# A change to a kernel

A Trainium2 kernel in raw Bass. Each change is traced through the code before it is run; then its result is given, and at the end why.

## The inputs

From the reference program:

~~~python
D_MODEL = 1024
BATCH = 1
SEQ = 512
DEPTH = 2
GRID_W = 64
CTX_LEN = 256
N_MIXERS = 2
NORM_EPS = 1e-6
MLA_HEADS = 8
QK_NOPE = 128
QK_ROPE = 64
V_DIM = 128
Q_LORA = 256
KV_LORA = 128
MLA_WIDTH = MLA_HEADS * V_DIM
MLA_IN_WIDTH = Q_LORA + KV_LORA + QK_ROPE + MLA_WIDTH
ROPE_AXIS_DIM = QK_ROPE // 2
ROPE_THETA = 10000.0
Q_BLOCK = 128
FOURIER_WIDTH = D_MODEL
FOURIER_GROUPS = 8
FOURIER_GROUP_DIM = FOURIER_WIDTH // FOURIER_GROUPS
N_MLA_LAYERS = (DEPTH + 1) // 2
N_FOURIER_LAYERS = DEPTH // 2
ADA_STD = 0.5 * D_MODEL ** -0.5
DEPTH_2 = 1
MOBA_HEADS = 8
MOBA_HEAD_DIM = 64
MOBA_BLOCK = 256
MOBA_TOPK = 3
MOBA_Q_CHUNK = 32
GLA_HEADS = 4
GLA_DK = D_MODEL // 2 // GLA_HEADS
GLA_DV = D_MODEL // GLA_HEADS
GLA_GATE_RANK = 16
GLA_GATE_TAU = 16.0
GLA_CHUNK = 64
T5_BUCKETS = 32
T5_MAX_DIST = 128
D_FF = 4 * D_MODEL
EPS = 1e-6
MOBA_WIDTH = MOBA_HEADS * MOBA_HEAD_DIM
GLA_K_WIDTH = GLA_HEADS * GLA_DK
GLA_V_WIDTH = GLA_HEADS * GLA_DV
D_IN = sum(IN_SPLIT_SIZES)
def setup_inputs(seed=0):
    out = dict(first_inputs(seed))
    for name, value in second_inputs(seed + 1).items():
        if name != "x":
            out[name + "_2"] = value
    return out
def setup_inputs(seed=0):
    import zlib
    import numpy as np
    out = dict(_drawn_inputs(seed))
    spreads = {}
    factors = {'ctx': 7.263,
     'norm_g': 8.0,
     'b_ada': 3.451,
     'mla_g_qa': 8.0,
     'mla_g_kva': 8.0,
     'moba_q_norm_g_2': 8.0,
     'moba_k_norm_g_2': 8.0,
     'gla_gate_bias_2': 4.037,
     'gla_out_norm_g_2': 3.493,
     't5_bias_2': 3.232}
    for name, (base, spread) in spreads.items():
        noise = np.random.default_rng([zlib.crc32(name.encode()), seed]).standard_normal(out[name].shape)
        drawn = base * np.exp(spread * noise) if base else spread * noise
        out[name] = jnp.asarray(drawn.astype(out[name].dtype))
    for name, factor in factors.items():
        out[name] = (out[name] * factor).astype(out[name].dtype)
    return out
~~~

## The kernel

This version passes the check below. Parts that the changes do not touch are left out, as marked.

~~~python
import math
from contextlib import ExitStack
import numpy as np
import concourse.bass as bass
from concourse import mybir
P = 128
T = 512
TC = 256
TK = T + TC
D = 1024
KC = D // P
TT = T // P
# ... lines 13 to 16 left out
ROPE = 64
# ... lines 18 to 35 left out
A0, G1, HD, MO, FG, FZ, FO, MV, MQ, GM, BM, GK, GO, GG, BG, WO, FF = (
# ... lines 37 to 80 left out
        self.sem, self.base, self.k = sem, 0, 0
# ... lines 82 to 90 left out
def build(nc, d):
# ... lines 92 to 96 left out
    with ctx:
        KB = 1024
        BASE = 16512
        def at(name, kb, shape, dt=f32):
            return nc.alloc_sbuf_tensor_at(name, shape, dt, offset=BASE + int(kb * KB))
        def sem(name):
            return ctx.enter_context(nc.semaphore(name))
        HT = at("residual", 0, [P, KC, T])
        UH = at("u_hi", 16, [P, KC, T], f32r)
        UL = at("u_lo", 32, [P, KC, T], f32r)
        RAW = at("w_raw", 48, [P, 2, KC * P])
        WH = at("w_hi", 56, [P, 4, KC * P], f32r)
        WL = at("w_lo", 72, [P, 4, KC * P], f32r)
        YH = at("y_hi", 88, [P, KC, T], f32r)
        YL = at("y_lo", 104, [P, KC, T], f32r)
        SG = at("gated", 120, [P, KC, T])
# ... lines 113 to 131 left out
        SQ = at("squares", 160, [P, 2, T])
        E = at("stage", 164, [P, 2, T])
        UCH = at("uc_hi", 88, [P, KC, TC], f32r)
        UCL = at("uc_lo", 96, [P, KC, TC], f32r)
# ... lines 136 to 141 left out
        CTOK = at("ctx_tok", 174, [P, TC // P, D])
# ... lines 143 to 147 left out
        CK = at("ckv", 140, [P, TK])
        KP = at("kp", 143, [ROPE, TK])
        RQ = at("cq_rstd", 146, [P, T])
        RKV = at("ckv_rstd", 148, [P, TK])
# ... lines 152 to 161 stand in the diff
        PA = at("probs", 112, [P, 2, TK])
        DFH, DFL = at("dft_tok_hi", 168, [P, 8, HALF], f32r), at("dft_tok_lo", 176, [P, 8, HALF], f32r)
        CDH, CDL = at("dft_dim_hi", 184, [P, 2 * GROUP], f32r), at("dft_dim_lo", 185, [P, 2 * GROUP], f32r)
# ... lines 165 to 194 left out
        PB = ctx.enter_context(nc.psum_tensor("psum", [P, 8 * T], f32))
        def bank(b, n=T, o=0):
            return PB[:, b * T + o:b * T + o + n]
        def kv_bank(c):
            return bank(4 + 2 * (c % 2) + c // 4, DV, (c // 2) % 2 * DV)
        def f(ap):
            return ap.bitcast(f32)
# ... lines 202 to 204 left out
        tile_done = sem("tile_done")
# ... lines 206 to 231 left out
        a_ss = sem("a0_sums")
        a_sqrt = sem("a0_sqrt")
        a_n = sem("a0_normed")
# ... lines 235 to 241 stand in the diff
        norm = {k: sem(f"norm_{k}") for k in ("h", "sq", "acc", "ss", "sqrt", "rstd", "e", "hi", "lo")}
        def so_far(n, k):
            return {"h": KC, "sq": KC, "acc": KC + 2, "ss": 1, "sqrt": 1, "rstd": 1}[k] * n if k not in ("e", "hi", "lo") else KC * max(n - 1, 0)
# ... lines 245 to 274 left out
        OUT = at("out_rows", 16, [P, TT, D])
        block = ctx.enter_context(nc.Block())
        def raw_count(t0, i, j, per=4):
# ... lines 278 to 283 stand in the diff
            sp.dma_start(XTOK[:], d["x"].rearrange("(m p) n -> p m n", p=P)).then_inc(s_x, 16)
            sp.dma_start(HONES[:], d["head_ones"]).then_inc(s_const, 16)
            sp.dma_start(CMASK[:], d["chunk_causal"]).then_inc(s_mask, 16)
# ... lines 287 to 327 left out
            for r in range(8):
                if r == 1:
                    sp.wait_ge(tile_done, 4)
# ... lines 331 to 338 left out
            def head_weights(i):
                for j in range(4):
                    sp.wait_ge(lo_done, tile_no(HD - 1, i, j))
# ... lines 342 to 351 left out
            sp.wait_ge(o_lo, HEADS)
# ... lines 353 to 370 left out
            sp.wait_ge(o_lo, HEADS + MH)
# ... lines 372 to 399 left out
        def _(pool):
# ... lines 401 to 450 left out
            with pool.Fori(0, 2) as i:
# ... lines 452 to 455 left out
                for j in range(4):
                    pool.wait_ge(o_lo, 4 * i + (HEADS + j + 1))
# ... lines 458 to 496 left out
        def _(act):
            def split_hi(t0, i, j, per=4):
                act.wait_ge(raw_full[j % 2], raw_count(t0, i, j, per))
                act.activation(WH[:, j, :], RAW[:, j % 2, :], ACT.Copy).then_inc(hi_done, 1)
# ... lines 501 to 514 left out
            act.activation(RSC[:, 0:6], RSC[:, 0:6], ACT.Sqrt, scale=1.0 / D, bias=EPST[:]).then_inc(row_ss, 1)
# ... lines 516 to 523 left out
            for n in range(2 * KC):
                c, lat = n % KC, n < KC
                act.wait_ge(u0_e, n + 1)
                act.activation(UH[:, c, :] if lat else UCH[:, c, :], E[:, n % 2, 0:T if lat else TC], ACT.Copy).then_inc(u0_hi, 1)
            for j in range(4):
                act.wait_ge(tile_done, j + 1)
                if j < 2:
                    act.activation(CQ[:, j, :], bank(j), ACT.Copy).then_inc(a_raw, 1)
                    act.activation(SQ[:, j, :], bank(j), ACT.Square).then_inc(a_sq, 1)
                elif j == 2:
                    act.wait_ge(a_ss, 2)
                    act.activation(CK[:, 0:TC], bank(4, TC), ACT.Copy)
                    act.activation(SQ[:, 1, 0:TC], bank(4, TC), ACT.Square).then_inc(a_sq, 1)
                    act.activation(SQ[:, 0, :], bank(2), ACT.Square).then_inc(a_sq, 1)
                    act.activation(CK[:, TC:TK], bank(2), ACT.Copy).then_inc(a_raw, 1)
                else:
                    act.wait_ge(a_n, 1)
                    act.activation(KP[:, 0:TC], bank(5, TC)[0:ROPE, :], ACT.Copy).then_inc(a_raw, 1)
                split_hi(G1, None, j)
            act.wait_ge(a_ss, 2)
            act.activation(RQ[:], bank(6), ACT.Sqrt, scale=1.0 / QL, bias=EPST[:]).then_inc(a_sqrt, 1)
            act.wait_ge(a_ss, 4)
            act.activation(RKV[:, 0:TC], bank(4, TC, TC), ACT.Sqrt, scale=1.0 / KVL, bias=EPST[:])
            act.activation(RKV[:, TC:TK], bank(7), ACT.Sqrt, scale=1.0 / KVL, bias=EPST[:]).then_inc(a_sqrt, 1)
# ... lines 548 to 552 left out
            act.activation(CKH[:], CK[:], ACT.Copy).then_inc(a_hi, 1)
            with act.Fori(0, 2) as i:
                for j in range(4):
                    act.wait_ge(tile_done, tile_no(G1 + 1, i, j))
                    act.activation(SG[:, 4 * i + j, :], bank(j), ACT.Silu).then_inc(sg1, 1)
                    split_hi(G1 + 4, i, j)
# ... lines 559 to 580 stand in the diff
                    act.activation(PA[:, q % 2, :], PB[:, (4 + 2 * (q % 2)) * T:(4 + 2 * (q % 2)) * T + TK], ACT.Exp, scale=MLA_SCALE,
                                   bias=NMAX[:, q % 2:q % 2 + 1], accum_out=PSUM_[:, q % 2:q % 2 + 1]).then_inc(s_exp, 1)
                def turned(j, q):
                    n = 16 * i + (4 * j + q)
# ... lines 585 to 614 stand in the diff
                        c = 4 * i + j
                        act.wait_ge(norm["h"], so_far(n, "h") + c + 1)
                        act.wait_ge(norm["acc"], so_far(n, "acc") + c + 1)
                        act.activation(SQ[:, j % 2, :], HT[:, c, :], ACT.Square).then_inc(norm["sq"], 1)
                        split_hi(t0 + 4, i, j)
            def root(n, b):
                act.wait_ge(norm["ss"], so_far(n, "ss") + 1)
                act.activation(RS[:], bank(b), ACT.Sqrt, scale=1.0 / D, bias=EPST[:]).then_inc(norm["sqrt"], 1)
            square_steps(0, MO)
            root(0, 4)
            for c in range(KC):
                act.wait_ge(norm["e"], so_far(0, "e") + c + 1)
                act.activation(UH[:, c, :], E[:, c % 2, :], ACT.Identity, bias=ADAL[1][:, c:c + 1]).then_inc(norm["hi"], 1)
# ... lines 628 to 630 left out
            with act.Fori(0, 2) as i:
                for j in range(4):
                    act.wait_ge(tile_done, tile_no(FG + 1, i, j))
                    act.activation(SG[:, 4 * i + j, :], bank(j), ACT.Silu).then_inc(sg1, 1)
                    split_hi(FG + 4, i, j)
            with act.Fori(0, 2) as i:
                def z_in(j):
                    act.wait_ge(tile_done, tile_no(FZ + 1, i, j))
# ... lines 639 to 641 left out
                    split_hi(FZ + 4, i, j)
# ... lines 643 to 664 left out
            for c in range(KC):
                act.wait_ge(norm["h"], so_far(2, "h") + c + 1)
                act.wait_ge(norm["acc"], so_far(2, "acc") + c + 1)
                act.activation(SQ[:, c % 2, :], HT[:, c, :], ACT.Square).then_inc(norm["sq"], 1)
            root(2, 5)
            def u_hi(n):
                for c in range(KC):
                    act.wait_ge(norm["e"], so_far(n, "e") + c + 1)
                    act.activation(UH[:, c, :], E[:, c % 2, :], ACT.Copy).then_inc(norm["hi"], 1)
            u_hi(2)
            for m in range(TT):
                act.wait_ge(tile_done, MV + m + 1)
# ... lines 677 to 679 left out
            with act.Fori(0, 2) as i:
                def sq(j):
                    act.wait_ge(tile_done, tile_no(MQ + 1, i, j))
                    if j >= 2:
                        act.wait_ge(q_ss, 4 * i + (j - 1))
                    act.activation(SQ[:, j % 2, :], bank(j), ACT.Square).then_inc(q_sq, 1)
                def rt(j):
# ... lines 687 to 689 left out
                    act.activation(RQS[:, j % 2, :], bank(4 + j % 2), ACT.Sqrt, scale=1.0 / MD, bias=EPST[:]).then_inc(q_rt, 1)
# ... lines 691 to 701 left out
                def exps(m, q):
                    act.wait_ge(s_max, 16 * i + (M0 + 4 * m + q + 1))
                    w = (q + 1) * P
                    act.activation(MP[:, q % 2, 0:w], MP[:, q % 2, 0:w], ACT.Exp, bias=NMAX[:, q % 2:q % 2 + 1],
                                   accum_out=PSUM_[:, q % 2:q % 2 + 1]).then_inc(s_exp, 1)
# ... lines 707 to 710 left out
                for m in range(4):
# ... lines 712 to 720 left out
                    act.wait_ge(o_mm, 4 * i + (HEADS + m + 1))
                    act.activation(YH[rows, 2 * i + m // 2, :], bank(m)[rows, :], ACT.Copy).then_inc(o_hi, 1)
                    split_hi(MQ + 4, i, m)
            with act.Fori(0, 2) as i:
                for j in range(4):
                    act.wait_ge(tile_done, tile_no(GM + 1, i, j))
                    act.activation(MX[:, 4 * i + j, :], bank(j), ACT.Sigmoid).then_inc(gm_s, 1)
                    split_hi(GM + 4, i, j)
            for j in range(4):
                act.wait_ge(tile_done, BM + j + 1)
# ... lines 731 to 783 left out
            with act.Fori(0, 2) as i:
                for j in range(4):
                    act.wait_ge(tile_done, tile_no(GG + 1, i, j))
                    act.activation(SG[:, 4 * i + j, :], bank(j), ACT.Sigmoid).then_inc(gg_s, 1)
                    split_hi(GG + 4, i, j)
            with act.Fori(0, 2) as i:
                for j in range(4):
                    c = 4 * i + j
                    act.wait_ge(tile_done, tile_no(BG + 1, i, j))
                    split_hi(BG + 4, i, j)
                    act.wait_ge(x_e, c + 1)
                    act.activation(UH[:, c, :], E[:, j % 2, :], ACT.Copy).then_inc(x_hi, 1)
# ... lines 796 to 798 left out
            def quarter(i):
                t0 = FF + 48 * (i is None)
                at8 = lambda k: 24 + k if i is None else 8 * i + k
                for b in range(8):
                    j = b % 4
                    act.wait_ge(tile_done, tile_no(t0 + (b // 4) * 4 + 1, i, j, 16))
# ... lines 805 to 811 left out
                for b in range(8 if i is not None else 4):
                    j = b % 4
                    act.wait_ge(tile_done, tile_no(t0 + 8 + (b // 4) * 4 + 1, i, j, 16))
# ... lines 815 to 822 left out
        def _(v):
# ... lines 824 to 838 left out
            for m in range(TT):
                v.tensor_scalar(XTOK[:, m, :], XTOK[:, m, :], RSC[:, m:m + 1], None, ALU.mult).then_inc(x_scaled, 1)
            for m in range(TC // P):
                v.tensor_scalar(CTOK[:, m, :], CTOK[:, m, :], RSC[:, TT + m:TT + m + 1], None, ALU.mult).then_inc(x_scaled, 1)
# ... lines 843 to 853 left out
            for n in range(2 * KC + 1):
                if n < 2 * KC:
# ... lines 856 to 860 left out
                    v.tensor_scalar(E[:, n % 2, 0:T if lat else TC], bank(c % 4) if lat else bank(4 + c % 2, TC),
                                    mul[:, c:c + 1], add[:, c:c + 1], ALU.mult, ALU.add).then_inc(u0_e, 1)
                if n >= 1:
# ... lines 864 to 867 left out
                    v.tensor_tensor(lo[:, c, :], E[:, m % 2, 0:T if lat else TC], f(hi[:, c, :]), ALU.subtract).then_inc(u0_lo, 1)
            swap = [16 + x for x in range(16)] + list(range(16))
            def rotate(out, src, tmp):
                v.tensor_tensor(out, src, COS[:], ALU.mult)
                link(v.stream_shuffle(tmp, src, swap))
                link(v.tensor_tensor(tmp, tmp, SIN[:], ALU.mult))
                return v.tensor_tensor(out, out, tmp, ALU.add)
            link(v.tensor_scalar(QGAIN[:], COLS[:, ROW["q_norm"]:ROW["q_norm"] + 1], MD ** -0.5, None, ALU.mult))
            v.wait_ge(s_rope, 32)
            v.wait_ge(tile_done, 4)
            rotate(KP[:, TC:TK], bank(3)[0:ROPE, :], E[0:ROPE, 0, :]).then_inc(a_n, 1)
# ... lines 879 to 881 left out
            v.scalar_tensor_tensor(CQ[:, 0, :], CQ[:, 0, :], COLS[:, gq:gq + 1], RQ[:], ALU.mult, ALU.mult)
            v.scalar_tensor_tensor(CQ[:, 1, :], CQ[:, 1, :], COLS[:, gq + 1:gq + 2], RQ[:], ALU.mult, ALU.mult).then_inc(a_n, 1)
            v.wait_ge(a_sqrt, 2)
            link(v.reciprocal(RKV[:], RKV[:]))
            v.scalar_tensor_tensor(CK[:], CK[:], COLS[:, gk:gk + 1], RKV[:], ALU.mult, ALU.mult).then_inc(a_n, 1)
            for n, (lo, hi, src) in enumerate(((KPL, KPH, KP), (CQL, CQH, CQ), (CKL, CKH, CK))):
                v.wait_ge(a_hi, n + 1)
                v.tensor_tensor(lo[:], src[:], f(hi[:]), ALU.subtract).then_inc(a_lo, 1)
            for r in range(8):
# ... lines 891 to 894 left out
                link(v.tensor_scalar(acc, w[:, 0, :], CACT[:, 0, 0:1], None, ALU.mult))
                for k in range(1, KC):
                    ins = v.scalar_tensor_tensor(acc, w[:, k, :], CACT[:, k, 0:1], acc, ALU.mult, ALU.add)
# ... lines 898 to 902 left out
            v.tensor_tensor(ADAL[0][:, 16:24], mod[:, 0:8, 0], COLS[:, b0 + 16:b0 + 24], ALU.add)
            link(v.tensor_tensor(ADAL[1][:], mod[:, 8:32, 0], COLS[:, b0 + 24:b0 + 48], ALU.add))
            link(v.scalar_tensor_tensor(MULL[1][:], ADAL[1][:, 8:16], 1.0, COLS[:, g0 + 8:g0 + 16], ALU.add, ALU.mult))
# ... lines 906 to 929 stand in the diff
                    link(v.reciprocal(PSUM_[:, 2 + par:3 + par], PSUM_[:, par:par + 1]))
                    v.tensor_scalar(PA[:, par, :], PA[:, par, :], PSUM_[:, 2 + par:3 + par], None, ALU.mult).then_inc(s_scaled, 1)
                def turned(j, q):
                    n = 16 * i + (4 * j + q)
                    v.wait_ge(t_hi, n + 1)
                    v.tensor_tensor(PTL[:, :, q * P:(q + 1) * P], PB[:, 2 * T:2 * T + TK].rearrange("p (k n) -> p k n", n=P),
                                    f(PTH[:, :, q * P:(q + 1) * P]), ALU.subtract).then_inc(t_lo, 1)
                def top(j, q):
                    n, par = 16 * i + (4 * j + q), q % 2
# ... lines 939 to 973 stand in the diff
                    for j in range(4):
                        c = 4 * i + j
                        v.wait_ge(tile_done, tile_no(t0 + 1, i, j))
                        v.scalar_tensor_tensor(HT[:, c, :], bank(j), gate[:, bass.ds(4 * i + (16 + j), 1)], HT[:, c, :], ALU.mult, ALU.add)\
# ... lines 978 to 984 left out
            for c in range(KC + 1):
                if c < KC:
                    if c >= 2:
                        v.wait_ge(norm["lo"], so_far(0, "lo") + c - 1)
                    v.scalar_tensor_tensor(E[:, c % 2, :], HT[:, c, :], MULL[1][:, c:c + 1], RS[:], ALU.mult, ALU.mult).then_inc(norm["e"], 1)
                if c >= 1:
                    m = c - 1
                    v.wait_ge(norm["hi"], so_far(0, "hi") + c)
                    v.scalar_tensor_tensor(UL[:, m, :], E[:, m % 2, :], ADAL[1][:, m:m + 1], f(UH[:, m, :]), ALU.add, ALU.subtract)\
                        .then_inc(norm["lo"], 1)
            v.wait_ge(df_hi, 1)
            v.tensor_tensor(CDL[:], CDR[:], f(CDH[:]), ALU.subtract).then_inc(df_lo, 1)
            v.wait_ge(df_hi, 2)
            v.tensor_tensor(DFL[:], DFR[:], f(DFH[:]), ALU.subtract).then_inc(df_lo, 1)
            with v.Fori(0, 2) as i:
                def z_in(j):
# ... lines 1001 to 1004 left out
                    v.tensor_tensor(ZF[:, j % 2, HALF:T], ZR[:, j % 2, 0:HALF], ZR[:, j % 2, HALF:T], ALU.subtract).then_inc(z_fold, 1)
                    v.wait_ge(z_hi, 4 * i + (j + 1))
                    v.tensor_tensor(ZL[:, j % 2, :], ZF[:, j % 2, :], f(ZH[:, j % 2, :]), ALU.subtract).then_inc(z_lo, 1)
                def a_in(j):
                    v.wait_ge(d_hi, 4 * i + (j + 1))
                    v.tensor_tensor(AL[:, j % 2, :], PB[:, 4 * T:6 * T], f(AH[:, j % 2, :]), ALU.subtract).then_inc(d_lo, 1)
                def y_in(j):
# ... lines 1012 to 1015 left out
                    v.tensor_tensor(E[:, j % 2, :].rearrange(two, two=2), bank(6 + j % 2).rearrange("p (two t) -> p two t", two=2),
                                    SG[:, 4 * i + j, :].rearrange(two, two=2), ALU.mult).then_inc(f_e, 1)
                    v.wait_ge(f_hi, 4 * i + (j + 1))
                    v.tensor_tensor(YL[:, 4 * i + j, :], E[:, j % 2, :], f(YH[:, 4 * i + j, :]), ALU.subtract).then_inc(f_lo, 1)
# ... lines 1020 to 1034 left out
            for c in range(KC):
                v.scalar_tensor_tensor(HT[:, c, :], HT[:, c, :], COLS[:, fg + c:fg + c + 1], RS[:], ALU.mult, ALU.mult).then_inc(norm["h"], 1)
            def u_split(n, gain):
                rstd(n)
                for c in range(KC + 1):
# ... lines 1040 to 1044 left out
                    if c >= 1:
                        m = c - 1
                        v.wait_ge(norm["hi"], so_far(n, "hi") + c)
                        v.tensor_tensor(UL[:, m, :], E[:, m % 2, :], f(UH[:, m, :]), ALU.subtract).then_inc(norm["lo"], 1)
            u_split(2, ROW["norm1"])
            for m in range(TT):
                v.wait_ge(v_hi, m + 1)
                v.tensor_tensor(VL[:, m, :], bank(m), f(VH[:, m, :]), ALU.subtract).then_inc(v_lo, 1)
            v.wait_ge(s_bias, 16)
            with v.Fori(0, 2) as i:
                steps.loop(i, 4 + 32)
                def normed(j):
# ... lines 1057 to 1061 left out
                    v.scalar_tensor_tensor(E[:, j % 2, :], bank(j), gain, RQS[:, j % 2, :], ALU.mult, ALU.mult).then_inc(q_e, 1)
                def low(j):
                    v.wait_ge(q_hi, 4 * i + (j + 1))
                    v.tensor_tensor(QKL[:, j, :], E[:, j % 2, :], f(QKH[:, j, :]), ALU.subtract).then_inc(q_lo, 1)
# ... lines 1066 to 1073 left out
                def top(m, q):
                    par, w = q % 2, (q + 1) * P
                    v.wait_ge(s_mm, 16 * i + (M0 + 4 * m + q + 1))
                    link(v.tensor_tensor(MP[:, par, 0:w], bank(4 + par, w), BIAS[:, 4 * i + m, T - w:T], ALU.add))
                    v.reduce_max(NMAX[:, par:par + 1], MP[:, par, 0:w], AX, negate=True).then_inc(s_max, 1)
                def scale(m, q):
                    par, w = q % 2, (q + 1) * P
                    v.wait_ge(s_exp, 16 * i + (M0 + 4 * m + q + 1))
                    link(v.reciprocal(PSUM_[:, 2 + par:3 + par], PSUM_[:, par:par + 1]))
                    v.tensor_scalar(MP[:, par, 0:w], MP[:, par, 0:w], PSUM_[:, 2 + par:3 + par], None, ALU.mult).then_inc(s_scaled, 1)
                def turned(m, q):
                    v.wait_ge(t_hi, 16 * i + (M0 + 4 * m + q + 1))
                    s = slice(q * P, (q + 1) * P)
                    v.tensor_tensor(MTL[:, 0:q + 1, s], bank(6 + q % 2, (q + 1) * P).rearrange("p (k n) -> p k n", n=P),
                                    f(MTH[:, 0:q + 1, s]), ALU.subtract).then_inc(t_lo, 1)
# ... lines 1089 to 1180 left out
            with v.Fori(0, 2) as i:
                steps.loop(i, 4)
                for j in range(4):
# ... lines 1184 to 1189 left out
                    v.tensor_tensor(UL[:, c, :], E[:, j % 2, :], f(UH[:, c, :]), ALU.subtract).then_inc(x_lo, 1)
            steps.leave(2)
            with v.Fori(0, 2) as i:
                for j in range(4):
                    c = 4 * i + j
                    v.wait_ge(tile_done, tile_no(WO + 1, i, j))
                    v.tensor_tensor(HT[:, c, :], bank(j), HT[:, c, :], ALU.add).then_inc(norm["h"], 1)
            u_split(3, ROW["norm2"])
            def quarter(i):
                t0 = FF + 48 * (i is None)
                at8 = lambda k: 24 + k if i is None else 8 * i + k
                for b in range(8):
# ... lines 1202 to 1204 left out
                    v.tensor_tensor(YL[:, b, :], SQ[:, b % 2, :], f(YH[:, b, :]), ALU.subtract).then_inc(f_ylo, 1)
                for b in range(8):
                    v.wait_ge(tile_done, tile_no(t0 + 8 + (b // 4) * 4 + 1, i, b % 4, 16))
# ... lines 1208 to 1214 left out
        def _(pe):
            def three(out, ah, al, bh, bl, first, last):
                pe.matmul(out, ah, bh, start=first, stop=False)
                pe.matmul(out, ah, bl, start=False, stop=False)
                return pe.matmul(out, al, bh, start=False, stop=last)
            def wsl(w, j, k):
                return w[:, j, k * P:(k + 1) * P]
            def product(t, j, xh, xl, n=KC, ready=None, before=0):
# ... lines 1223 to 1227 left out
                mm.then_inc(tile_done, 1)
# ... lines 1229 to 1278 left out
            for j in range(4):
                pe.wait_ge(lo_done, j + 1)
                for k in range(KC):
                    if j == 0:
                        pe.wait_ge(u0_lo, k + 1)
                    mm = three(bank(j), wsl(WH, j, k), wsl(WL, j, k), UH[:, k, :], UL[:, k, :], k == 0, k == KC - 1)
                if j >= 2:
                    for k in range(KC):
                        pe.wait_ge(u0_lo, KC + k + 1)
                        mm = three(bank(2 + j, TC), wsl(WH, j, k), wsl(WL, j, k), UCH[:, k, :], UCL[:, k, :], k == 0, k == KC - 1)
                mm.then_inc(tile_done, 1)
                if j == 2:
                    for n in range(2):
                        pe.wait_ge(a_sq, n + 1)
                        pe.matmul(bank(6), ONES[:], SQ[:, n, :], start=n == 0, stop=n == 1).then_inc(a_ss, 1)
            pe.wait_ge(a_sq, 3)
            pe.matmul(bank(4, TC, TC), ONES[:], SQ[:, 1, 0:TC], start=True, stop=True).then_inc(a_ss, 1)
            pe.wait_ge(a_sq, 4)
            pe.matmul(bank(7), ONES[:], SQ[:, 0, :], start=True, stop=True).then_inc(a_ss, 1)
            pe.wait_ge(a_raw, 4)
            for r in range(8):
                product(G1 + r, r % 4, UH, UL)
                pe.wait_ge(ada_used, r + 1)
                for b in range(4):
                    mm = pe.matmul(bank(5, 2, 2 * (4 * r + b)), E[:, r % 2, b * P:(b + 1) * P], ONES[:, 0:2], start=True, stop=True)
                mm.then_inc(ada_mm, 1)
# ... lines 1305 to 1342 stand in the diff
                    n = 16 * i + (4 * j + q)
                    pe.wait_ge(s_scaled, n + 1)
                    if q >= 1:
                        pe.wait_ge(t_lo, n)
# ... lines 1347 to 1377 stand in the diff
                pe.matmul(bank(b), ONES[:], ACC[:], start=True, stop=True).then_inc(norm["ss"], 1)
            sums(0, 4)
            linear(FG, UH, UL, ready=norm["lo"], before=so_far(0, "lo"))
            pe.wait_ge(df_lo, 2)
            with pe.Fori(0, 2) as i:
                def dims(j):
# ... lines 1384 to 1386 left out
                    for q in range(4):
                        s = slice(q * P, (q + 1) * P)
                        mm = three(bank(4, 2 * GROUP, 2 * GROUP * q), ZH[:, j % 2, s], ZL[:, j % 2, s], CDH[:], CDL[:], True, True)
                    mm.then_inc(d_mm, 1)
                def toks(j):
# ... lines 1392 to 1394 left out
                    for odd in range(2):
                        for k in range(4):
                            q, sine = 2 * odd + k // 2, k % 2
                            s = slice(2 * GROUP * q + GROUP * sine, 2 * GROUP * q + GROUP * (sine + 1))
                            mat = 2 * (2 * odd + sine) + k // 2
                            mm = three(bank(6 + j % 2, HALF, HALF * odd), AH[:, j % 2, s], AL[:, j % 2, s],
                                       DFH[:, mat, :], DFL[:, mat, :], k == 0, k == 3)
                    mm.then_inc(f_mm, 1)
                def lin(j):
                    product(tile_no(FZ, i, j), j, UH, UL)
# ... lines 1405 to 1419 left out
            def rows_product(t0, m, b, ready=None, before=0):
# ... lines 1421 to 1427 left out
                mm.then_inc(tile_done, 1)
# ... lines 1429 to 1431 left out
            with pe.Fori(0, 2) as i:
                def lin(j):
                    product(tile_no(MQ, i, j), j, UH, UL)
                def ss(j):
                    pe.wait_ge(q_sq, 4 * i + (j + 1))
                    pe.matmul(bank(4 + j % 2), HONES[:], SQ[:, j % 2, :], start=True, stop=True).then_inc(q_ss, 1)
# ... lines 1438 to 1445 left out
                def scores(m, q):
                    n, w = 16 * i + (M0 + 4 * m + q), (q + 1) * P
                    if m == 0 and q == 0:
                        pe.wait_ge(q_lo, 4 * i + 4)
                    if q >= 2:
                        pe.wait_ge(s_max, n - 1)
                    rows = slice(MD * (m % 2), MD * (m % 2 + 1))
                    s = slice(q * P, (q + 1) * P)
                    three(bank(4 + q % 2, w), QKH[rows, m // 2, s], QKL[rows, m // 2, s],
                          QKH[rows, 2 + m // 2, 0:w], QKL[rows, 2 + m // 2, 0:w], True, True).then_inc(s_mm, 1)
                def turn(m, q):
                    n = 16 * i + (M0 + 4 * m + q)
                    pe.wait_ge(s_scaled, n + 1)
                    if q >= 2:
                        pe.wait_ge(t_lo, n - 1)
                    for k in range(q + 1):
                        mm = pe.transpose(bank(6 + q % 2, P, k * P), MP[:, q % 2, k * P:(k + 1) * P], IDENT[:])
                    mm.then_inc(t_mm, 1)
                for m in range(4):
# ... lines 1465 to 1478 left out
                    mm.then_inc(o_mm, 1)
            linear(GM, UH, UL)
            for j in range(4):
                pe.wait_ge(lo_done, BM + j + 1)
                if j == 0:
                    pe.wait_ge(o_lo, HEADS + MH)
# ... lines 1485 to 1488 left out
                mm.then_inc(tile_done, 1)
# ... lines 1490 to 1601 left out
~~~

## The check

Each version is built for the chip and then run in the instruction-level simulator with its race detector on. The run must end, and the outputs must be finite and agree with the reference within bounds. A version can fail by a data race, a semaphore race, a deadlock, NaN or inf, wrong values, a read of memory that it has not written, or a refusal by the build. The simulator fills memory that was never written with NaN and refuses most reads of bytes that still belong to an earlier tile. The race detector takes semaphore waits and drains, with what follows from them, as order. Queue order serves between TensorE's matmuls and transposes, except in the row-tile case below; on another engine it does not order a compute instruction's write after an earlier compute instruction's read, whatever the distance. It also counts as data races, when nothing orders them, two engines on one PSUM bank and 32-partition quadrant, reads included; two matmuls from different row tiles of one tiling mode into one bank and quadrant; and two Pool instructions in which different Q7 cores both read or both write the same 16 partitions, the cores being counted from each operand's start partition. A wait on an engine's compute instruction covers its earlier compute instructions. Most reads of SBUF or PSUM bytes last written under another tensor's name are refused, padding included.

## Change 1, to the kernel above

~~~diff
--- before.py
+++ after.py
@@ -152,10 +152,11 @@
         CQH, CQL = at("cq_hi", 168, [P, 2, T], f32r), at("cq_lo", 172, [P, 2, T], f32r)
         CKH, CKL = at("ckv_hi", 176, [P, TK], f32r), at("ckv_lo", 179, [P, TK], f32r)
         KPH, KPL = at("kp_hi", 182, [ROPE, TK], f32r), at("kp_lo", 185, [ROPE, TK], f32r)
-        KNH, KNL = at("kn_hi", 188, [P, TK], f32r), at("kn_lo", 191, [P, TK], f32r)
+        KNH = [at("kn_hi0", 188, [P, TK], f32r), at("kn_hi1", 204, [P, TK], f32r)]
+        KNL = [at("kn_lo0", 191, [P, TK], f32r), at("kn_lo1", 162, [P, TK], f32r)]
         VAH, VAL = at("va_hi", 194, [P, TK // P, P], f32r), at("va_lo", 197, [P, TK // P, P], f32r)
         COS, SIN = at("cos", 200, [ROPE, T]), at("sin", 202, [ROPE, T])
-        QPF = at("qp", 204, [ROPE, T])
+        QPF, QPR = at("qp", 118, [ROPE, T]), at("qp_raw", 156, [ROPE, T])
         QNH, QNL = at("qn_hi", 136, [P, 2, T], f32r), at("qn_lo", 140, [P, 2, T], f32r)
         QPH, QPL = at("qp_hi", 144, [ROPE, 2, T], f32r), at("qp_lo", 148, [ROPE, 2, T], f32r)
         PTH, PTL = at("pt_hi", 88, [P, TK // P, T], f32r), at("pt_lo", 100, [P, TK // P, T], f32r)
@@ -235,7 +236,7 @@
         a_hi, a_lo = sem("a0_hi"), sem("a0_lo")
         sg1 = sem("gate1_done")
         kv_raw = sem("kv_up_loaded")
-        un_mm, un_e, un_hi, un_lo = sem("unit_mm"), sem("unit_rope"), sem("unit_hi"), sem("unit_lo")
+        un_mm, un_raw, un_e, un_hi, un_lo = sem("unit_mm"), sem("unit_raw"), sem("unit_rope"), sem("unit_hi"), sem("unit_lo")
         s_mm, s_max, s_exp, s_scaled = sem("scores_mm"), sem("scores_max"), sem("scores_exp"), sem("probs_scaled")
         t_mm, t_hi, t_lo = sem("probs_turned"), sem("turned_hi"), sem("turned_lo")
         o_mm, o_e, o_hi, o_lo = sem("pv_mm"), sem("o_gated"), sem("o_hi"), sem("o_lo")
@@ -278,6 +279,14 @@
             return 16 * (t0 // 2 + j // 2 + 1) + (0 if i is None else 8 * per * i)
         def tile_no(t0, i, j, per=4):
             return t0 + j if i is None else per * i + (t0 + j)
+        units = [(0, u) for u in range(4)]
+        for j in range(4):
+            units += [(j + 1, u) for u in range(4)] * (j < 3) + [(j, 4), (j, 5)]
+        UPR = len(units)
+        def unit_no(j, u):
+            return units.index((j, u)) + 1
+        def unit_mm_no(j, u):
+            return sum(1 for x in units[:unit_no(j, u)] if x[1] < 5)
         @block.sync
         def _(sp):
             sp.dma_start(IDENT[:], d["identity"]).then_inc(s_const, 16)
@@ -559,22 +568,23 @@
             with act.Fori(0, 2) as i:
                 def unit(j, u):
                     par = j % 2
-                    if u == 4:
+                    if u == 5:
                         act.wait_ge(tile_done, tile_no(HD + 1, i, j))
                     elif u != 1:
-                        act.wait_ge(un_mm, 16 * i + (4 * j + u + 1))
+                        act.wait_ge(un_mm, (UPR - 4) * i + unit_mm_no(j, u))
                     if u == 0:
                         act.activation(QNH[:, par, :], bank(0), ACT.Copy).then_inc(un_hi, 1)
                     elif u == 1:
                         act.wait_ge(un_e, 4 * i + (j + 1))
                         act.activation(QPH[:, par, :], QPF[:], ACT.Copy).then_inc(un_hi, 1)
                     elif u == 2:
-                        act.activation(KNH[:, TC:TK], bank(0), ACT.Copy).then_inc(un_hi, 1)
+                        act.activation(KNH[par][:, TC:TK], bank(0), ACT.Copy).then_inc(un_hi, 1)
                     elif u == 3:
-                        act.activation(KNH[:, 0:TC], bank(0, TC), ACT.Copy)
-                        act.activation(VAH[:, 0:2, :], bank(0, TC, TC), ACT.Copy).then_inc(un_hi, 1)
+                        act.activation(KNH[par][:, 0:TC], bank(0, TC), ACT.Copy).then_inc(un_hi, 1)
+                    elif u == 4:
+                        act.activation(VAH[:, 0:4, :], bank(0), ACT.Copy).then_inc(un_hi, 1)
                     else:
-                        act.activation(VAH[:, 2:6, :], bank(0), ACT.Copy).then_inc(un_hi, 1)
+                        act.activation(VAH[:, 4:6, :], bank(0, TC), ACT.Copy).then_inc(un_hi, 1)
                 def exps(j, q):
                     n = 16 * i + (4 * j + q)
                     act.wait_ge(s_max, n + 1)
@@ -585,30 +595,44 @@
                     act.wait_ge(t_mm, n + 1)
                     act.activation(PTH[:, :, q * P:(q + 1) * P], PB[:, 2 * T:2 * T + TK].rearrange("p (k n) -> p k n", n=P),
                                    ACT.Copy).then_inc(t_hi, 1)
-                for u in range(5):
+                def rope_raw(j):
+                    act.wait_ge(un_mm, (UPR - 4) * i + unit_mm_no(j, 1))
+                    act.activation(QPR[:], bank(0)[0:ROPE, :], ACT.Copy).then_inc(un_raw, 1)
+                def output(j):
+                    act.wait_ge(o_e, 4 * i + (j + 1))
+                    act.activation(UH[:, 4 * i + j, :], E[:, 1, :], ACT.Copy).then_inc(o_hi, 1)
+                unit(0, 0)
+                rope_raw(0)
+                for u in range(1, 4):
                     unit(0, u)
+                exps(0, 0)
+                exps(0, 1)
                 for j in range(4):
                     nxt = j < 3
-                    exps(j, 0)
-                    exps(j, 1)
-                    split_hi(HD + 4, i, j)
                     if nxt:
                         unit(j + 1, 0)
+                    if j:
+                        output(j - 1)
+                    if nxt:
+                        rope_raw(j + 1)
                     turned(j, 0)
                     exps(j, 2)
                     if nxt:
                         unit(j + 1, 1)
+                        unit(j + 1, 2)
+                        unit(j + 1, 3)
                     turned(j, 1)
                     exps(j, 3)
-                    if nxt:
-                        unit(j + 1, 2)
+                    unit(j, 4)
                     turned(j, 2)
+                    if nxt:
+                        exps(j + 1, 0)
+                    unit(j, 5)
                     turned(j, 3)
-                    act.wait_ge(o_e, 4 * i + (j + 1))
-                    act.activation(UH[:, 4 * i + j, :], E[:, 0, :], ACT.Copy).then_inc(o_hi, 1)
-                    if nxt:
-                        unit(j + 1, 3)
-                        unit(j + 1, 4)
+                    if nxt:
+                        exps(j + 1, 1)
+                    split_hi(HD + 4, i, j)
+                output(3)
             def square_steps(n, t0):
                 with act.Fori(0, 2) as i:
                     for j in range(4):
@@ -906,24 +930,20 @@
             with v.Fori(0, 2) as i:
                 steps.loop(i, 4 * 10)
                 def unit(j, u):
-                    par, n = j % 2, 20 * i + (5 * j + u)
-                    if u == 1:
-                        v.wait_ge(un_mm, 16 * i + (4 * j + u + 1))
-                        rotate(QPF[:], bank(0)[0:ROPE, :], SQ[0:ROPE, 0, :]).then_inc(un_e, 1)
-                    v.wait_ge(un_hi, n + 1)
+                    par = j % 2
+                    v.wait_ge(un_hi, UPR * i + unit_no(j, u))
                     if u == 0:
                         v.tensor_tensor(QNL[:, par, :], bank(0), f(QNH[:, par, :]), ALU.subtract).then_inc(un_lo, 1)
                     elif u == 1:
                         v.tensor_tensor(QPL[:, par, :], QPF[:], f(QPH[:, par, :]), ALU.subtract).then_inc(un_lo, 1)
                     elif u == 2:
-                        v.tensor_tensor(KNL[:, TC:TK], bank(0), f(KNH[:, TC:TK]), ALU.subtract).then_inc(un_lo, 1)
+                        v.tensor_tensor(KNL[par][:, TC:TK], bank(0), f(KNH[par][:, TC:TK]), ALU.subtract).then_inc(un_lo, 1)
                     elif u == 3:
-                        v.tensor_tensor(KNL[:, 0:TC], bank(0, TC), f(KNH[:, 0:TC]), ALU.subtract)
-                        v.tensor_tensor(VAL[:, 0:2, :], bank(0, TC, TC).rearrange("p (k n) -> p k n", n=P),
-                                        f(VAH[:, 0:2, :]), ALU.subtract).then_inc(un_lo, 1)
+                        v.tensor_tensor(KNL[par][:, 0:TC], bank(0, TC), f(KNH[par][:, 0:TC]), ALU.subtract).then_inc(un_lo, 1)
                     else:
-                        v.tensor_tensor(VAL[:, 2:6, :], bank(0).rearrange("p (k n) -> p k n", n=P),
-                                        f(VAH[:, 2:6, :]), ALU.subtract).then_inc(un_lo, 1)
+                        blocks, n = (slice(0, 4), T) if u == 4 else (slice(4, 6), TC)
+                        v.tensor_tensor(VAL[:, blocks, :], bank(0, n).rearrange("p (k n) -> p k n", n=P), f(VAH[:, blocks, :]), ALU.subtract)\
+                            .then_inc(un_lo, 1)
                 def scale(j, q):
                     n, par = 16 * i + (4 * j + q), q % 2
                     v.wait_ge(s_exp, n + 1)
@@ -939,35 +959,57 @@
                     v.wait_ge(s_mm, n + 1)
                     link(v.reduce_max(NMAX[:, 2 + par:3 + par], PB[:, (4 + 2 * par) * T:(4 + 2 * par) * T + TK], AX))
                     v.tensor_scalar(NMAX[:, par:par + 1], NMAX[:, 2 + par:3 + par], -MLA_SCALE, None, ALU.mult).then_inc(s_max, 1)
-                for u in range(5):
+                def rope(j):
+                    v.wait_ge(un_raw, 4 * i + (j + 1))
+                    rotate(QPF[:], QPR[:], SQ[0:ROPE, 0, :]).then_inc(un_e, 1)
+                def output(j):
+                    v.wait_ge(o_mm, 4 * i + (j + 1))
+                    v.tensor_tensor(E[:, 1, :], bank(1), SG[:, 4 * i + j, :], ALU.mult).then_inc(o_e, 1)
+                def output_lo(j):
+                    v.wait_ge(o_hi, 4 * i + (j + 1))
+                    v.tensor_tensor(UL[:, 4 * i + j, :], E[:, 1, :], f(UH[:, 4 * i + j, :]), ALU.subtract).then_inc(o_lo, 1)
+                unit(0, 0)
+                rope(0)
+                for u in range(1, 4):
                     unit(0, u)
+                top(0, 0)
+                scale(0, 0)
+                top(0, 1)
+                scale(0, 1)
                 for j in range(4):
                     nxt = j < 3
-                    top(j, 0)
-                    top(j, 1)
-                    scale(j, 0)
+                    top(j, 2)
                     if nxt:
                         unit(j + 1, 0)
-                    scale(j, 1)
+                    if j:
+                        output(j - 1)
+                    if nxt:
+                        rope(j + 1)
                     turned(j, 0)
-                    top(j, 2)
+                    scale(j, 2)
                     if nxt:
                         unit(j + 1, 1)
-                    scale(j, 2)
+                        unit(j + 1, 2)
+                    top(j, 3)
+                    if nxt:
+                        unit(j + 1, 3)
                     turned(j, 1)
-                    top(j, 3)
-                    if nxt:
-                        unit(j + 1, 2)
                     scale(j, 3)
+                    if j:
+                        output_lo(j - 1)
+                    if nxt:
+                        top(j + 1, 0)
+                    unit(j, 4)
                     turned(j, 2)
+                    if nxt:
+                        scale(j + 1, 0)
+                        top(j + 1, 1)
+                    unit(j, 5)
                     turned(j, 3)
-                    v.wait_ge(o_mm, 4 * i + (j + 1))
-                    v.tensor_tensor(E[:, 0, :], bank(1), SG[:, 4 * i + j, :], ALU.mult).then_inc(o_e, 1)
-                    v.wait_ge(o_hi, 4 * i + (j + 1))
-                    v.tensor_tensor(UL[:, 4 * i + j, :], E[:, 0, :], f(UH[:, 4 * i + j, :]), ALU.subtract).then_inc(o_lo, 1)
-                    if nxt:
-                        unit(j + 1, 3)
-                        unit(j + 1, 4)
+                    if nxt:
+                        scale(j + 1, 1)
+                output(3)
+                output_lo(3)
             steps.leave(2)
             def residual(n, t0, gate):
                 with v.Fori(0, 2) as i:
@@ -1305,38 +1347,37 @@
             pe.wait_ge(a_lo, 3)
             with pe.Fori(0, 2) as i:
                 def unit(j, u):
-                    slot, n = j, 20 * i + (5 * j + u)
                     if u == 0:
                         pe.wait_ge(lo_done, tile_no(HD + 1, i, j))
-                    if not (j == 0 and u == 0):
-                        pe.wait_ge(un_lo, n)
-                    wq = lambda w, k, o: w[:, slot, 192 * k + o:192 * k + o + P]
-                    wk = lambda w, o: w[:, slot, 2 * 192 + o:2 * 192 + o + P]
+                    if u == 2:
+                        pe.wait_ge(un_raw, 4 * i + (j + 1))
+                    elif unit_no(j, u) > 1:
+                        pe.wait_ge(un_lo, UPR * i + (unit_no(j, u) - 1))
+                    wq = lambda w, k, o: w[:, j, 192 * k + o:192 * k + o + P]
+                    wk = lambda w, o: w[:, j, 2 * 192 + o:2 * 192 + o + P]
                     if u < 2:
                         for k in range(2):
                             mm = three(bank(0), wq(WH, k, NOPE * u), wq(WL, k, NOPE * u), CQH[:, k, :], CQL[:, k, :], k == 0, k == 1)
                     elif u == 2:
                         mm = three(bank(0), wk(WH, 0), wk(WL, 0), CKH[:, TC:TK], CKL[:, TC:TK], True, True)
                     elif u == 3:
-                        three(bank(0, TC), wk(WH, 0), wk(WL, 0), CKH[:, 0:TC], CKL[:, 0:TC], True, True)
-                        for m in range(2):
+                        mm = three(bank(0, TC), wk(WH, 0), wk(WL, 0), CKH[:, 0:TC], CKL[:, 0:TC], True, True)
+                    else:
+                        first = 4 * (u - 4)
+                        for m in range(first, min(first + 4, TK // P)):
                             s = slice(m * P, (m + 1) * P)
-                            mm = three(bank(0, P, TC + m * P), CKH[:, s], CKL[:, s], wk(WH, P), wk(WL, P), True, True)
-                    else:
-                        for m in range(2, 6):
-                            s = slice(m * P, (m + 1) * P)
-                            mm = three(bank(0, P, (m - 2) * P), CKH[:, s], CKL[:, s], wk(WH, P), wk(WL, P), True, True)
-                    mm.then_inc(tile_done if u == 4 else un_mm, 1)
+                            mm = three(bank(0, P, (m - first) * P), CKH[:, s], CKL[:, s], wk(WH, P), wk(WL, P), True, True)
+                    mm.then_inc(tile_done if u == 5 else un_mm, 1)
                 def scores(j, q):
                     n, par = 16 * i + (4 * j + q), q % 2
                     if q == 0:
-                        pe.wait_ge(un_lo, 20 * i + (5 * j + 5))
+                        pe.wait_ge(un_lo, UPR * i + unit_no(j, 3))
                     if q >= 2:
                         pe.wait_ge(s_exp, n - 1)
                     s = slice(q * P, (q + 1) * P)
                     for b, (k0, k1) in enumerate(((0, T), (T, TK))):
                         out = bank(4 + 2 * par + b, k1 - k0)
-                        three(out, QNH[:, j % 2, s], QNL[:, j % 2, s], KNH[:, k0:k1], KNL[:, k0:k1], True, False)
+                        three(out, QNH[:, j % 2, s], QNL[:, j % 2, s], KNH[j % 2][:, k0:k1], KNL[j % 2][:, k0:k1], True, False)
                         mm = three(out, QPH[:, j % 2, s], QPL[:, j % 2, s], KPH[:, k0:k1], KPL[:, k0:k1], False, True)
                     mm.then_inc(s_mm, 1)
                 def turn(j, q):
@@ -1347,31 +1388,41 @@
                     for k in range(TK // P):
                         mm = pe.transpose(bank(2, P, k * P), PA[:, q % 2, k * P:(k + 1) * P], IDENT[:])
                     mm.then_inc(t_mm, 1)
-                for u in range(5):
-                    unit(0, u)
-                for j in range(4):
-                    nxt = j < 3
-                    scores(j, 0)
-                    scores(j, 1)
-                    if nxt:
-                        unit(j + 1, 0)
-                    turn(j, 0)
-                    scores(j, 2)
-                    if nxt:
-                        unit(j + 1, 1)
-                    turn(j, 1)
-                    scores(j, 3)
-                    if nxt:
-                        unit(j + 1, 2)
-                    turn(j, 2)
-                    turn(j, 3)
+                def output(j):
+                    pe.wait_ge(un_lo, UPR * i + unit_no(j, 5))
                     pe.wait_ge(t_lo, 16 * i + (4 * j + 4))
                     for k in range(TK // P):
                         mm = three(bank(1), VAH[:, k, :], VAL[:, k, :], PTH[:, k, :], PTL[:, k, :], k == 0, k == TK // P - 1)
                     mm.then_inc(o_mm, 1)
+                for u in range(4):
+                    unit(0, u)
+                scores(0, 0)
+                scores(0, 1)
+                for j in range(4):
+                    nxt = j < 3
+                    scores(j, 2)
+                    if nxt:
+                        unit(j + 1, 0)
+                    if j:
+                        output(j - 1)
+                    if nxt:
+                        unit(j + 1, 1)
+                    turn(j, 0)
+                    if nxt:
+                        unit(j + 1, 2)
+                    scores(j, 3)
                     if nxt:
                         unit(j + 1, 3)
-                        unit(j + 1, 4)
+                    turn(j, 1)
+                    if nxt:
+                        scores(j + 1, 0)
+                    unit(j, 4)
+                    turn(j, 2)
+                    if nxt:
+                        scores(j + 1, 1)
+                    unit(j, 5)
+                    turn(j, 3)
+                output(3)
             linear(MO, UH, UL, ready=o_lo)
             def sums(n, b):
                 pe.wait_ge(norm["acc"], so_far(n, "acc") + KC + 2)
~~~

### Trace

1. The diff, hunk by hunk.
   - Layout: KNH and KNL become two buffers each (188/204 and 191/162 KiB), QPF moves from 204 to 118, and QPR is new at 156.
   - Semaphores: `un_raw` is added.
   - Tables: `units`, `UPR`, `unit_no` and `unit_mm_no` are added.
   - ScalarE: units 0..5, `rope_raw`, `output`, and a new schedule. V is split as 4+2 blocks, and E slot 1 replaces slot 0.
   - VectorE: `rope`, `output`, `output_lo`, and a new schedule.
   - TensorE `unit`/`scores`: bank 0 units with new waits, and `scores` waits for unit 3 only.
   - TensorE schedule: `scores(j + 1, 0)` and `scores(j + 1, 1)` move inside trip j, and `output(j - 1)` moves into the next trip.

2. Layout. TK is 768, so a KN buffer takes 3 KiB.
   - `kn_hi1` ends at 207 KiB: 16512 + 207*1024 = 228480 bytes, below 224 KiB = 229376.
   - `kn_lo1` covers 162 to 165: SQ slot 1 and the first KiB of E slot 0. The loop now uses only `SQ[0:ROPE, 0, :]` (160 to 162) and `E[:, 1, :]` (166 to 168), so neither overlaps.
   - QPF at 118 to 120 lies between PA (112 to 118) and SG (120).
   - QPR at 156 to 158 is clear of QPL (to 152) and SQ (160). Whatever else lies there is in lines left out.
   - Each new name is written before it is read: QPR by `rope_raw`, QPF by `rotate`, KNH[1] and KNL[1] by `unit(1, 2)` and `unit(1, 3)`.

3. Counts. `units` is (0,0..3); (1,0..3),(0,4),(0,5); (2,0..3),(1,4),(1,5); (3,0..3),(2,4),(2,5); (3,4),(3,5). That is 4 + 6 + 6 + 6 + 2 = 24.
   - `un_hi` and `un_lo` rise 24 per trip. `un_mm` rises 20, since unit 5 increments `tile_done`, so `(UPR - 4) * i` agrees.
   - The TensorE order `unit(0,0..3)`, then (1,0),(1,1),(1,2),(1,3),(0,4),(0,5), is the list's order. ScalarE and VectorE keep it too.
   - `steps.loop(i, 4 * 10)`: per head there are two links in `rotate`, four in `scale` and four in `top`, still 10.

4. Bank 0. Does `unit(j, 2)` overwrite unit 1 too early? It waits `un_raw`, incremented by the ScalarE copy that is the sole reader of unit 1. VectorE ropes from QPR. Other units wait `un_lo` of the previous unit, which follows both readers. Closed by `pe.wait_ge(un_raw, 4 * i + (j + 1))`.

5. QPR and QPF reuse. `rope_raw(j+1)` writes QPR after `un_mm` of (j+1,1). That matmul waited for `un_lo` of (j+1,0), which VectorE issues after `rope(j)`. QPF is rewritten after `un_raw`, behind the same chain, so the reads in both unit(j,1) instructions are covered.

6. E slot 1. `output(j)` on VectorE rewrites what `output_lo(j-1)` read. It waits `o_mm`; TensorE `output(j)` waited `un_lo` of (j,5), which VectorE issues after `output_lo(j-1)`. ScalarE's read is covered by `o_hi`. Closed.

7. VAH/VAL and PTH/PTL. Unit (j,4) comes after `output(j-1)` on the TensorE queue, and its `un_mm` gates the ScalarE write. `turn(j,0)` also follows `output(j-1)`, so writes of PTH come after its reads. `turn(j,0)` has no `t_lo` wait of its own, but `output(j-1)` waited `t_lo` at 4(j-1)+4, so banks 2 and 3 are free.

8. PA, NMAX, PSUM_. `exps(j+1,0)` writes PA slot 0 after ScalarE `turned(j,2)`, which waited `t_mm` of `turn(j,2)`. `top(j+1,0)` follows `scale(j,2)`, so `exps(j,2)` has finished with NMAX slot 0. Likewise `top(j+1,1)` follows `scale(j,3)`. Closed.

9. Score banks 4 and 5. `scores(1,0)`, now issued in trip j=0 after `turn(0,1)`, overwrites the banks that `scores(0,2)` filled. Has `exps(0,2)` finished? It waits `un_lo` at `unit_no(1,3)` = 8. VectorE order is `top(0,2)`, unit(1,0), `rope(1)`, `turned(0,0)`, `scale(0,2)`, unit(1,1), unit(1,2), `top(0,3)`, unit(1,3). `scale(0,2)` waited `s_exp` >= 3, so `exps(0,2)` is complete. Closed by the `un_lo` wait.

10. Score banks 6 and 7. `scores(1,1)`, issued in trip j=0 after `turn(0,2)`, overwrites the banks of `scores(0,3)`. Their readers are `top(0,3)` on VectorE and `exps(0,3)` on ScalarE. `top(0,3)` precedes unit(1,3), so `un_lo` >= 8 covers it.
    For `exps(0,3)`: q is 1, so neither `if q == 0` nor `if q >= 2` supplies a wait in `scores`. Everything TensorE waited for before it:
    - `scores(1,0)` and `unit(0,4)`: `un_lo` >= 8, unit (1,3).
    - `turn(0,2)`: n = 2, so `s_scaled` >= 3 (`scale(0,2)`) and `t_lo` >= 2 (`turned(0,1)`).

11. Does any of these imply `exps(0,3)`, which would be `s_exp` >= 4? VectorE continues unit(1,3), `turned(0,1)`, `scale(0,3)`, `top(1,0)`. The `s_exp` >= 4 wait stands in `scale(0,3)`, after the `t_lo` increment that brings it to 2. ScalarE order is units (1,1),(1,2),(1,3), `turned(0,1)`, `exps(0,3)`, unit(0,4), `turned(0,2)`. VectorE's `turned(0,1)` waits `t_hi` >= 2, the instruction just before `exps(0,3)`. Nothing TensorE has seen lies behind `exps(0,3)`.
    So `PB[:, 6 * T:6 * T + TK]` may still be read by `activation(PA[:, 1, :], ...)` while the score matmuls write banks 6 and 7. The Trainium skill's page on PSUM says that TensorE writing and ScalarE reading one bank and quadrant together is a collision that the hardware does not arbitrate.

12. Did the old schedule need this wait? Its `scores(j+1,1)` came after `turn(j,3)`, which waits `s_scaled` for (j,3), behind that exponential. The move before `turn(j,3)` dropped that order. Only `s_exp` >= 4 or something after it would restore it. The same pair recurs for j = 1 and 2 and for both outer trips. The first `scores(0,1)` of trip i=1 is safe, since `output(3)` of the earlier trip follows `turn(3,3)`.

13. Deadlock? In trip j=0, `scores(0,2)` needs `exps(0,0)`, already issued. `turn(0,0)` needs `scale(0,0)`, done before the loop. `exps(0,2)` needs `top(0,2)`, and unit(1,1) needs `rope(1)` from `un_raw`. `turn(0,2)` needs `scale(0,2)` and `turned(0,1)`, and `exps(1,0)` needs `top(1,0)`, which precedes unit(0,4) on VectorE. Each wait has its producer earlier on another queue, with no cycle. In trip 3 the `nxt` branches drop out on all three engines alike.

14. Weighing. Addresses, counters, bank 0 reuse and the other double buffers hold. One missing order remains: `scores(1,1)` on TensorE against `exps(0,3)` on ScalarE in banks 6 and 7. Timing may let the exponential finish first, since a transpose step lies between, but the detector takes order from waits and none covers the pair. A data race is forecast, met in the first trip of the head loop.

Verdict before the run: it fails with a data race (chance of passing: 4 in 100).

### Result

The version failed with a data race.

~~~text
PsumBankConflict: PSUM bank conflict (core 0): PE WRITE(psum) and the earlier Activation READ(psum) both use PSUM bank 6, partitions 0-31, and nothing orders them: the earlier instruction is Activation instruction #92 and engine PE is only synchronized with Activation instructions through #91.
Prior Instruction I-1981 : ACT Activation wait:S[scores_max]>=R[Activation_tmp_1978] out=[dt.float32@probs_123_set+768:[[1536, 128], [1, 768]], dt.float32@prob_sum_72_set+1:[[4, 128], [1, 1]]] in=[dt.float32@psum_set+3072:[[4096, 128], [1, 768]], dt.float32@neg_max_71_set+1:[[4, 128], [1, 1]], 0.07216878364870323, 0] func=ActivationFunctionType.Exp  update:S[scores_exp]++1
Current Instruction I-6576 :  PE Matmult out=[dt.float32@psum_set+3072:[[4096, 128], [1, 512]]] in=[dt.float32r@kn_hi1_108_set:[[768, 128], [1, 512]], dt.float32r@qn_hi_117_set+640:[[1024, 128], [1, 128]]] start_tensor_calc=True stop_tensor_calc=False tile_size=(128, 128) tile_position=(0, 0) 
~~~

## Trying a fix

Steps 10 to 12 found it: the Matmult from `kn_hi1` is `scores(1,1)` writing bank 6, and Activation #92 is `exps(0,3)`, while PE is ordered only through #91. The repair must make each advanced score tile wait for the exponential two tiles earlier, `s_exp >= n - 1`.

~~~diff
--- before.py
+++ after.py
@@ -1373,5 +1373,5 @@
                     if q == 0:
                         pe.wait_ge(un_lo, UPR * i + unit_no(j, 3))
-                    if q >= 2:
+                    if j or q >= 2:
                         pe.wait_ge(s_exp, n - 1)
                     s = slice(q * P, (q + 1) * P)
~~~

For `scores(1,1)`, n - 1 is 4, exactly `exps(0,3)`; later heads and trip 1 follow the same count. `scores(0,3)` and `turn(0,1)` precede the new wait, so `exps(0,3)` can finish and no cycle appears. For q = 0 the wait repeats an order already held by `un_lo`. Link counts and memory stay as they are. The remaining risk is a second fault hidden behind the first, likely an overlap of `qp_raw` or `kn_hi1` with a left-out tensor. Chance of passing: 87 in 100.

The patched version passed the check.

The run confirms that the added wait orders the pair in the check, which showed no deadlock and no second fault; the patched version was not run on a chip. The patch cures the fault and keeps the new schedule, giving up only the overlap of `scores(j + 1, 1)` with `exps(j, 3)`. "each advanced score tile" is too wide: q = 0 was already ordered. The overlap with left-out tensors was a guess; none showed.

## Why change 1 failed

The deciding rule, from the message and the Trainium skill's PSUM page, is that two engines may not share a bank and quadrant unordered. Before the change, the wait of `turn(j, 3)` for scaled probabilities supplied that order. The page has TensorE writing against a ScalarE read raise an error and return wrong data, so a chip is harmed whenever the two overlap. That overlap was not run on a chip.

The trace in hindsight. The forecast before the first run was right. Steps 10 to 12 decided it. Two statements are too wide, without effect on the verdict: the list that step 10 calls everything leaves out earlier waits such as `s_exp` >= 2 in `scores(0, 3)`, and in step 4 `unit(0, 0)` has no `un_lo` wait, its second outer trip being covered by the one in `output(3)`. The patched version, which differs only in the guard of the wait, had no deadlock in the check and no conflict in the reuses of steps 4 to 8. It does not test step 9's argument alone, because the new guard also makes `scores(1, 0)` wait `s_exp` >= 3, which is `exps(0, 2)`. Step 2 left the other users of QPR's bytes to lines left out; the pass shows no conflict there in the check.

To carry over. When a matmul on a two-deep set of PSUM banks is moved ahead of an instruction that used to wait for the previous reader, recompute for each parity which wait now covers that reader, including the early indices that a guard such as `q >= 2` skips.
